# A change to a kernel

A Trainium2 kernel in raw Bass. Each change is traced through the code before it is run; then its result is given, and at the end why.

## The inputs

From the reference program:

~~~python
D_MODEL = 1024
BATCH = 1
SEQ = 512
DEPTH = 1
CTX_LEN = 256
GRID_W = 64
RET_W = D_MODEL // 2
RET_HEADS = 4
RET_HEAD_DIM = RET_W // RET_HEADS
FOURIER_W = D_MODEL - RET_W
FOURIER_GROUPS = 4
FOURIER_GROUP_DIM = FOURIER_W // FOURIER_GROUPS
MIX_W = RET_W + FOURIER_W
IN_W = 4 * RET_W + FOURIER_W
D_FF = ((8 * D_MODEL // 3 + 127) // 128) * 128
CONV_WIDTH = 3
CHUNK = 128
ROPE_BASE = 10000.0
NORM_EPS = 1e-6
N_MOD = 6
CONV_WIDTH_2 = D_MODEL // 2
CONV_KERNEL = 31
N_HEADS = 8
HEAD_DIM = 64
ATT_WIDTH = N_HEADS * HEAD_DIM
N_BRANCH = 2
D_FF_2 = -(-8 * D_MODEL // (3 * 256)) * 256
IN_COLS = 2 * CONV_WIDTH_2 + 3 * ATT_WIDTH + N_BRANCH * D_MODEL
Q_BLOCK = 128
EPS = 1e-6
_drawn_inputs = setup_inputs
def setup_inputs(seed=0):
    out = dict(first_inputs(seed))
    for name, value in second_inputs(seed + 1).items():
        if name != "x":
            out[name + "_2"] = value
    return out
def setup_inputs(seed=0):
    import zlib
    import numpy as np
    out = dict(_drawn_inputs(seed))
    spreads = {}
    factors = {'conv_b': 5.012,
     'pre_mix_g_2': 5.974,
     'post_mix_g_2': 6.766,
     'pre_ffn_g_2': 16.84,
     'post_ffn_g_2': 29.122,
     'conv_b_2': 8.0,
     'conv_ln_g_2': 29.369,
     'conv_ln_b_2': 28.141}
    for name, (base, spread) in spreads.items():
        noise = np.random.default_rng([zlib.crc32(name.encode()), seed]).standard_normal(out[name].shape)
        drawn = base * np.exp(spread * noise) if base else spread * noise
        out[name] = __import__('jax').numpy.asarray(drawn.astype(out[name].dtype))
    for name, factor in factors.items():
        out[name] = (out[name] * factor).astype(out[name].dtype)
    return out
~~~

## The kernel

This version passes the check below. Parts that the changes do not touch are left out, as marked.

~~~python
from contextlib import ExitStack
import numpy as np
import concourse.bass as bass
from concourse import mybir
P = 128
D, L, LC = 1024, 512, 256
KT = D // P
TT, TC = L // P, LC // P
HEADS, HD = 4, 128
RET = HEADS * HD
GROUPS = 4
FF = ((8 * D // 3 + 127) // 128) * 128
FT = FF // P
# ... lines 14 to 23 left out
C_UP = 15
C_DOWN = C_UP + FT
C_U = C_DOWN + 12
C_K2, C_V2, C_Q2, C_GATES = C_U + 4, C_U + 6, C_U + 8, C_U + 10
C_MERGE = C_GATES + 8
C_O = C_MERGE + 4
C_UP2 = C_O + 4
C_DOWN2 = C_UP2 + FT
# ... lines 32 to 68 left out
def build(nc, weights, ada, ada_later, x_t, ctx_t, vecs, rope, band, pos, csd, masks, sel, x_rows, gain_row, out):
    F, R = mybir.dt.float32, mybir.dt.float32r
    ALU, ACT = mybir.AluOpType, mybir.ActivationFunctionType
    mult, add, sub = ALU.mult, ALU.add, ALU.subtract
    stack = ExitStack()
    with stack:
        KB = 1024
# ... lines 76 to 113 left out
        U = base[0]
# ... lines 115 to 149 left out
        mixH, mixL = over("mixH", [P, KT, L], U + 32 * KB, R), over("mixL", [P, KT, L], U + 48 * KB, R)
        GH, GL = over("GH", [P, FT, L], U, R), over("GL", [P, FT, L], U + 44 * KB, R)
# ... lines 152 to 155 left out
        q2H, q2L = over("q2H", [P, 4, L], U + 16 * KB, R), over("q2L", [P, 4, L], U + 24 * KB, R)
# ... lines 157 to 176 left out
        bank = [stack.enter_context(nc.psum_tensor(f"bank{i}", [P, 512], F)) for i in range(8)]
# ... lines 178 to 221 left out
        def _(sp):
# ... lines 223 to 241 left out
            for c in range(3, C_U + 5):
                load_chunk(c)
            sp.dma_start(mask_in[:, :, :], masks).then_inc(s.mask_in, 16)
            for c in range(C_U + 5, N_CHUNKS):
# ... lines 246 to 252 left out
        def _(pool):
# ... lines 254 to 283 left out
        def _(act):
# ... lines 285 to 431 left out
            def mix_rounded(g):
                act.wait_ge(s.mix_sum, g + 1)
                A(mixH[:, 4 + g, :], mixF[:, g % 2, :], ACT.Copy).then_inc(s.mix_hi, 1)
# ... lines 435 to 439 left out
            def gate_hi(i):
                act.wait_ge(s.g_mul, i + 1)
                A(mixH[:, i, :], scratch[:, i % 2, :], ACT.Copy).then_inc(s.mix_hi, 1)
# ... lines 443 to 521 left out
            next_norm(1, C_UP)
            act.preload_act_table(ACT.Silu)
            for t in range(FT):
# ... lines 525 to 527 left out
                for x, tmp in enumerate((tA, tB)):
                    act.wait_ge(s.mm_done, done(C_UP + t, x, 2))
                    A(tmp[:, j, :], bank[2 * (t % 3) + x][:, :], ACT.Identity, bias=v("cb", x * FT + t),
                      scale=v("cw", 2 * FT + x * FT + t)).then_inc(s.conv_mid, 1)
                if t:
                    split_hi(C_UP + t + 2)
# ... lines 534 to 536 left out
                A(GH[:, t, :], tB[:, j, :], ACT.Copy).then_inc(s.ffn_hi, 1)
            down_phase(1, C_DOWN)
            next_norm(2, C_U)
            for i in range(4):
                if i in (1, 2):
                    split_hi(C_U + i + 2)
                act.wait_ge(s.mm_done, done(C_U + i, 1, 2))
# ... lines 544 to 640 left out
            next_norm(3, C_UP2)
            act.preload_act_table(ACT.Silu)
            for t in range(FT):
                j = t % 2
                if t:
                    split_hi(C_UP2 + t + 2)
                act.wait_ge(s.mm_done, done(C_UP2 + t, 0, 2))
# ... lines 648 to 651 left out
                A(GH[:, t, :], tB[:, j, :], ACT.Copy).then_inc(s.ffn_hi, 1)
# ... lines 653 to 665 left out
        def _(dve):
# ... lines 667 to 705 left out
            def ada_steps(n):
                for _ in range(n):
                    ada_step()
            mod_n = [0]
            def modulation(summed, a, b):
# ... lines 711 to 713 left out
                TT_(mod[:, a:b], bank[7][:, a:b], bias, add).then_inc(s.mod_read, 1)
                dve.wait_ge(s.mod_read, mod_n[0])
# ... lines 716 to 890 left out
            def unfold(g):
# ... lines 892 to 897 left out
                TT_(mixL[:, 4 + g, :], mixF[:, g % 2, :], mixH[:, 4 + g, :], sub).then_inc(s.mix_lo, 1)
            def gate(i):
# ... lines 900 to 902 left out
                TT_(mixL[:, i, :], scratch[:, i % 2, :], mixH[:, i, :], sub).then_inc(s.mix_lo, 1)
# ... lines 904 to 1037 left out
            out_phase(0, C_OUT, B_OUT, C_UP, (2, 1, 1, 0))
            assert ada_next[0] == STEPS_UP, ada_next
            for t in range(FT):
# ... lines 1041 to 1051 left out
                if t:
                    split_lo(C_UP + t + 2)
# ... lines 1054 to 1058 left out
                TT_(GL[:, t, :], tB[:, j, :], GH[:, t, :], sub).then_inc(s.ffn_lo, 1)
# ... lines 1060 to 1062 left out
            down_phase(1, C_DOWN, B_DOWN, C_U)
            assert ada_next[0] == STEPS, ada_next
            for i in range(4):
                if i in (1, 2):
                    split_lo(C_U + i + 2)
# ... lines 1068 to 1070 left out
            def conv_taps(count):
                for _ in range(count):
# ... lines 1073 to 1085 left out
            for c0, ready in ((C_K2, s.k2_hi), (C_V2, s.mm_done), (C_Q2, s.q2_hi)):
                for i in range(4):
# ... lines 1088 to 1100 left out
                    else:
                        ins = STT(q2L[:, i, :], bank[i][:, :], HD2 ** -0.5, q2H[:, i, :], mult, sub)
# ... lines 1103 to 1117 left out
            def head_pair(a):
# ... lines 1119 to 1121 left out
                TT_(q2L[:, a, :], bank[4 + a % 2][:, :], q2H[:, a, :], sub).then_inc(s.o2_lo, 1)
# ... lines 1123 to 1180 left out
            out_phase(2, C_O, B_O, C_UP2)
# ... lines 1182 to 1185 left out
            for t in range(FT):
                j = t % 2
                if t:
                    split_lo(C_UP2 + t + 2)
# ... lines 1190 to 1194 left out
                dve.wait_ge(s.mm_done, done(C_UP2 + t, 1, 2))
                TT_(tB[:, j, :], tA[:, j, :], bank[2 * (t % 3) + 1][:, :], mult).then_inc(s.bank_free, 2)
                dve.wait_ge(s.ffn_hi, FT + t + 1)
                TT_(GL[:, t, :], tB[:, j, :], GH[:, t, :], sub).then_inc(s.ffn_lo, 1)
# ... lines 1199 to 1216 left out
        def _(pe):
            mm = nc.tensor.matmul
            def mm3(o, lh, ll, rh, rl, start, stop, skip=False):
                mm(o, lh, rh, start=start, stop=False, skip_group_check=skip)
                mm(o, lh, rl, start=False, stop=False, skip_group_check=skip)
                return mm(o, ll, rh, start=False, stop=stop, skip_group_check=skip)
            def have(c):
                pe.wait_ge(s.lo_done, c + 1)
            def wblock(c, k, a, b):
                slot = c % SLOTS
                return WH[:, slot, 256 * k + a:256 * k + b], WL[:, slot, 256 * k + a:256 * k + b]
            def project(o, c, n, src_h, src_l, ks, start=True, stop=True, ready=None):
                for x, (kb, k) in enumerate(ks):
                    if ready is not None:
                        pe.wait_ge(ready[0], ready[1] + x + 1)
                    wh, wl = wblock(c, kb, P * n, P * n + P)
                    ins = mm3(o, wh, wl, src_h[:, k, :], src_l[:, k, :], start and x == 0, stop and x == len(ks) - 1)
                return ins
            def project_pair(c, src_h, src_l, ks, ready, of):
                for x, (kb, k) in enumerate(ks):
                    pe.wait_ge(ready[0], ready[1] + x + 1)
                    for n in range(2):
                        wh, wl = wblock(c, kb, P * n, P * n + P)
# ... lines 1240 to 1243 left out
            def mod_sum(first, groups):
                pe.wait_ge(s.ada_read, KT * (first + groups))
                for q in range(4):
                    at = 32 * first + q
                    ins = mm(bank[7][32 * q:32 * q + 32, KT * first:KT * (first + groups)], selT[:, :],
# ... lines 1249 to 1252 left out
            def token_sums(b, src, start, stop):
                for q in range(4):
                    ins = mm(bank[b][32 * q:32 * q + 32, 0:P], ones[:, 0:32], src[:, P * q:P * q + P], start=start,
                             stop=stop, skip_group_check=True)
                return ins
            def spread(b, src):
                for q in range(4):
                    ins = mm(bank[b][:, P * q:P * q + P], lift[:, q:q + 1].to_broadcast([P, P]), src[:, :], start=True,
                             stop=True, skip_group_check=True)
                return ins
            def turn(c):
                pe.wait_ge(s.mod0_row, c + 1)
                for j in range(2):
                    ins = mm(bank[2 + c % 2][:, 2 * j:2 * j + 2], m0row[:, c % 2, P * j:P * j + P], selT[:, 0:2],
                             start=True, stop=True, skip_group_check=True)
                ins.then_inc(s.mod0_done, 1)
            for c in range(ADA_FIRST + 2):
                if c < ADA_FIRST:
                    pe.wait_ge(adaf_in[c], 16)
                    for k in range(KT):
                        q = 32 * (k % 4)
                        ins = mm(bank[6 + c % 2][q:q + 32, 0:256], csil_pair[:, k, :], adaf[:, c, 256 * k:256 * k + 256],
                                 start=(k < 4), stop=(k >= 4), skip_group_check=True)
                    ins.then_inc(s.mod0_sum, 1)
                if c == 0:
                    pe.wait_ge(s.sq_used, KT - 1)
                    mm(bank[5][:, :], ones[:, :], sqacc[:, :], start=True, stop=True).then_inc(s.stat_done, 1)
                    token_sums(4, sqacc[:, :], True, True).then_inc(s.xsum_done, 1)
                    pe.wait_ge(s.sel_in, 16)
                if c == 2:
                    have(0)
                for n in range(2):
                    if c >= 2:
                        k = c - 2
                        pe.wait_ge(s.h_lo, k + 1)
                        wh, wl = wblock(0, k, P * n, P * n + P)
# ... lines 1289 to 1294 left out
            for k in range(KT):
                if k == 4:
                    have(1)
                for n in range(2):
                    wh, wl = wblock(1, k, P * n, P * n + P)
# ... lines 1300 to 1302 left out
                if k == 5:
                    pe.wait_ge(s.sq_used, 2 * (KT - 1))
                    pe.wait_ge(s.sxx_ready, 1)
                    mm(bank[4][:, 0:LC], ones[:, :], csqacc[:, :], start=True, stop=True).then_inc(s.stat_done, 1)
            for p in range(2):
                slot, c = 0, C_KV + 2 * p
                have(c)
# ... lines 1310 to 1327 left out
                for tt in range(TC):
                    for k in range(KT):
                        pe.wait_ge(s.hc_lo, k + 1)
                        wh, wl = wblock(c, k, 0, 256)
# ... lines 1332 to 1335 left out
                have(c)
                for b in range(3):
# ... lines 1338 to 1345 left out
                    for half in range(2):
                        hh, hl = (hH, hL) if b < 2 else (hcH, hcL)
                        tt = 2 * b + half if b < 2 else half
                        for k in range(KT):
                            wh, wl = wblock(c, k, 0, 256)
# ... lines 1351 to 1354 left out
            def o_stat(h):
# ... lines 1356 to 1358 left out
                mm(bank[1][:, :], ones[:, :], scratch[:, 1, :], start=True, stop=True).then_inc(s.ostat_done, 1)
            pe.wait_ge(s.kc_lo, 4)
            for i in range(TT * HEADS + 2):
# ... lines 1362 to 1375 left out
                if i >= 2:
# ... lines 1377 to 1381 left out
                    mm(bank[6 if h % 2 == 0 else 0][:, :], vF[:, j, hs], aF[:, (i - 2) % 4, :], start=(j == 0),
                       stop=(j == TT - 1)).then_inc(s.pv_done, 1)
                if i == 2 or TT <= i < TT * HEADS and i % TT == 0:
                    h = i // TT
                    if h:
                        pe.wait_ge(s.cross_read, h)
                    else:
                        pe.wait_ge(s.state_lo, 2)
                    for d in range(2):
                        ins = mm3(bank[2 + d][:, :], sH[:, d, h, :], sL[:, d, h, :], qH[:, h, :], qL[:, h, :],
                                  True, True)
                    ins.then_inc(s.cross_done, 1)
                if TT <= i < TT * HEADS and i % TT == 3:
                    o_stat(i // TT - 1)
            mod_sum(0, 1)
            def f_tile(i):
                if i % 2 == 0:
                    have(C_F + i // 2)
                if i >= 2:
                    pe.wait_ge(s.f_sum, i - 1)
                else:
                    pe.wait_ge(s.cross_read, HEADS)
                project(bank[2 + i % 2][:, :], C_F + i // 2, i % 2, hH, hL, ALL).then_inc(s.mm_done, step(i % 2, 2))
            def features(g):
                pe.wait_ge(s.f_lo, g + 1)
                if g >= 2:
                    pe.wait_ge(s.fc_lo, g - 1)
                for part in range(2):
                    for half in range(2):
                        at = slice(HALF * part + P * half, HALF * part + P * half + P)
                        ws = slice(P * part, P * part + P)
                        ins = mm3(bank[4 + g % 2][:, at], fH[:, g, at], fL[:, g, at], csdH[:, ws], csdL[:, ws],
                                  True, True, True)
                ins.then_inc(s.fc_done, 1)
            def tokens(g):
                slot = C_DFT % SLOTS
                pe.wait_ge(s.fc_lo, g + 1)
                if g >= 2:
                    pe.wait_ge(s.mix_sum, g - 1)
                even = bank[6 if g % 2 == 0 else 2]
                odd = bank[7 if g % 2 == 0 else 3]
                mm3(even[:, 300:302], csdH[:, 0:P], csdL[:, 0:P], fH[:, g, HALF:HALF + 2], fL[:, g, HALF:HALF + 2],
                    True, True, True)
                for part, o in enumerate((even, odd)):
                    for st in range(2):
                        at = slice(HALF * part + P * st, HALF * part + P * st + P)
                        ws = slice(FOLD * (2 * st + part), FOLD * (2 * st + part + 1))
                        ins = mm3(o[:, 0:FOLD], fcH[:, g % 2, at], fcL[:, g % 2, at], WH[:, slot, ws], WL[:, slot, ws],
                                  st == 0, st == 1, True)
                ins.then_inc(*((s.dft_done, 1) if g < GROUPS - 1 else (s.mm_done, 16)))
            def g_tile(i):
                if i % 2 == 0:
                    have(C_G[i // 2])
                if i >= 2:
                    pe.wait_ge(s.g_silu, i - 1)
                project(bank[i % 2][:, :], C_G[i // 2], i % 2, hH, hL, ALL).then_inc(s.mm_done, step(i % 2, 2))
            f_tile(0)
            o_stat(HEADS - 1)
            f_tile(1)
            f_tile(2)
            pe.wait_ge(s.csd_lo, 1)
            features(0)
            f_tile(3)
            features(1)
            have(C_DFT)
            pe.wait_ge(s.o_sum, HEADS)
            pe.wait_ge(s.mod_read, 1)
            tokens(0)
            pe.wait_ge(s.oroot_ready, HEADS)
            g_tile(0)
            features(2)
            features(3)
            pe.wait_ge(s.f_sum, GROUPS)
            tokens(1)
            g_tile(1)
            tokens(2)
            tokens(3)
            g_tile(2)
            g_tile(3)
            def early_stats(m):
                pe.wait_ge(s.sq_added, 6 * m + 6)
                token_sums(4, sums[m][:, 0, :], True, False)
                if m < 3:
# ... lines 1465 to 1484 stand in the diff
                    pe.wait_ge(s.h_hi, at + k + 1)
                    for j in range(2):
                        for x in range(2):
                            wh, wl = wblock(c + j, k, P * x, P * x + P)
                            o = bank[banks[j] + x][:, :]
                            mm(o, wh, hH[:, k, :], start=(k == 0), stop=False)
                            mm(o, wl, hH[:, k, :], start=False, stop=False)
                    pe.wait_ge(s.h_lo, at + k + 1)
                    for j in range(2):
                        for x in range(2):
                            wh, wl = wblock(c + j, k, P * x, P * x + P)
                            ins = mm(bank[banks[j] + x][:, :], wh, hL[:, k, :], start=False, stop=(k == KT - 1))
                            if k == KT - 1:
                                ins.then_inc(s.mm_done, step(x, 2))
            def third(c, bank0, m):
                for k in range(KT):
                    if k == 6:
                        have(c)
                    elif k % 2 == 0:
                        pe.wait_ge(s.lo_part, 3 * m + k // 2 + 1)
                    for x in range(2):
                        wh, wl = wblock(c, k, P * x, P * x + P)
                        ins = mm3(bank[bank0 + x][:, :], wh, wl, hH[:, k, :], hL[:, k, :], k == 0, k == KT - 1)
                        if k == KT - 1:
                            ins.then_inc(s.mm_done, step(x, 2))
            def free(t):
                pe.wait_ge(s.bank_free, t - 3)
            def out_phase(m, c0, free0, src_h, src_l, ready, order=ALL):
                for p in range(4):
                    have(c0 + p)
                    for n in range(2):
                        t = 2 * p + n
                        if m == 0 and t == KT - 1:
                            mod_sum(1, 2)
                        if free0 + t >= 4:
                            free(free0 + t)
                        else:
                            pe.wait_ge(s.g_silu, 4)
                        if t == KT - 1:
                            project(bank[3][:, :], c0 + p, n, src_h, src_l, order[:-1], True, False)
                            early_stats(m)
                            project(bank[3][:, :], c0 + p, n, src_h, src_l, order[-1:], False, True)\
                                .then_inc(s.mm_done, step(n, 2))
                        elif p:
                            project(bank[t % 4][:, :], c0 + p, n, src_h, src_l, order).then_inc(s.mm_done, step(n, 2))
                    if p == 0:
                        project_pair(c0, src_h, src_l, order, ready, 2)
                late_stats(m)
            def down_phase(m, c0, free0, tiles_before):
                for p in range(4):
                    for j in range(3):
                        c = c0 + 3 * p + j
                        have(c)
                        ks = [(k, 8 * j + k) for k in range(min(8, FT - 8 * j))]
                        for n in range(2):
                            t = 2 * p + n
                            o = bank[Y_BANKS[m][t % 4]][:, :]
                            if j == 0:
                                free(free0 + t)
                            last = j == 2 and t == KT - 1
                            if last:
                                project(o, c, n, GH, GL, ks[:-1], False, False)
                                early_stats(m)
                            ins = project(o, c, n, GH, GL, ks[-1:] if last else ks, j == 0, j == 2,
                                          ready=(s.ffn_lo, tiles_before + 8 * j) if p == 0 and n == 0 else None)
                            if j == 2:
                                ins.then_inc(s.mm_done, step(n, 2))
                            elif n == 1:
                                ins.then_inc(s.mm_done, 16)
                        if m == 1 and 3 * p + j == 3:
                            mod_sum(5, 1)
                late_stats(m)
            out_phase(0, C_OUT, B_OUT, mixH, mixL, (s.mix_lo, 0), [(k, k) for k in MIX_ORDER])
            pe.wait_ge(s.bank_free, B_UP)
            lead(C_UP, (0, 2), KT)
            third(C_UP + 2, 4, 0)
            for t in range(3, FT):
                have(C_UP + t)
                for x in range(2):
                    pe.wait_ge(s.bank_free, B_UP + 2 * (t - 3) + x + 1)
                    project(bank[2 * (t % 3) + x][:, :], C_UP + t, x, hH, hL, ALL).then_inc(s.mm_done, step(x, 2))
# ... lines 1566 to 1568 left out
            lead(C_U, U_BANKS, 2 * KT)
            third(C_U + 2, U_BANKS[2], 1)
            have(C_U + 3)
            pe.wait_ge(s.bank_free, B_U + 4)
            for x in range(2):
                project(bank[U_BANKS[3] + x][:, :], C_U + 3, x, hH, hL, ALL).then_inc(s.mm_done, step(x, 2))
            def tiles_of(c0, free0):
                for i in range(4):
                    c, n = c0 + i // 2, i % 2
                    if n == 0:
                        have(c)
# ... lines 1580 to 1582 left out
            for part in range(2):
                c, slot = C_V2 + part, (C_V2 + part) % SLOTS
                have(c)
# ... lines 1586 to 1598 left out
            def gate_free(q):
                if q == 1:
                    pe.wait_ge(s.mod_read, 6)
# ... lines 1602 to 1611 left out
            def gate_half():
# ... lines 1613 to 1615 left out
                if part == 0:
                    if i % 2 == 0:
                        have(C_GATES + i // 2)
# ... lines 1619 to 1621 left out
                if part:
                    ins.then_inc(s.mm_done, step(i % 2, 2))
                    if i in (11, 13):
                        gate_free(q + 1)
                        pe.wait_ge(s.ln_part, 3 if i == 11 else 6)
                        mm(bank[6 + (q + 1) % 2][:, :], ones[:, :], lnsq[:, 0, :], start=True, stop=True)\
                            .then_inc(s.lnstat_done, 1)
            def scores(p):
# ... lines 1630 to 1638 left out
                for n, (kx, qx) in enumerate(((k2H, q2H), (k2H, q2L), (k2L, q2H))):
                    for e in range(2):
                        r = slice(64 * e, 64 * e + 64)
                        mm(bank[2 * (p % 2) + e][:, 0:w], kx[r, a, ks], qx[r, a, qs], start=(n == 0), stop=False,
                           skip_group_check=True)
                for e in range(2):
                    mm(bank[2 * (p % 2) + e][:, 0:P], maskR[:, 0, :], maskR[:, 1, :], start=False, stop=True,
                       skip_group_check=True).then_inc(s.z_done, 1)
            def arguments(p):
                x = p % 4
                for e in range(2):
                    pe.wait_ge(s.sp_lo, 2 * p + e + 1)
                    for y in range(x + 1):
# ... lines 1652 to 1654 left out
                        mm(o, lhs, spH[:, e, at:at + wy], start=False, stop=False, skip_group_check=True)
                        ins = mm(o, lhs, spL[:, e, at:at + wy], start=False, stop=(y == x), skip_group_check=True)
                    ins.then_inc(s.arg_done, 1)
            def values(p):
                a, x = divmod(p, 4)
                w = P * (x + 1)
                for e in range(2):
# ... lines 1662 to 1665 left out
                    mm(bank[4 + a % 2][r, L - w:L], v2F[:, 3 - x, P * a + 64 * e:P * a + 64 * e + 64], atF[:, e, 0:w],
# ... lines 1667 to 1682 left out
            for p in range(4):
                have(C_MERGE + p)
                for x, y in ((0, 1), (1, 1), (0, 0), (1, 0)) if p == 0 else ((0, 1), (0, 0), (1, 1), (1, 0)):
                    if 2 * p + x >= 2:
                        free(B_MERGE + 4 * p + 2 * x + 1)
                    src = (cH, cL) if y == 0 else (q2H, q2L)
# ... lines 1689 to 1695 left out
            lead(C_UP2, (0, 2), 3 * KT)
            third(C_UP2 + 2, 4, 2)
            for t in range(3, FT):
                have(C_UP2 + t)
                for x in range(2):
                    pe.wait_ge(s.bank_free, B_UP2 + 2 * (t - 3) + x + 1)
                    project(bank[2 * (t % 3) + x][:, :], C_UP2 + t, x, hH, hL, ALL).then_inc(s.mm_done, step(x, 2))
            def rows(q, t, half, first, last):
                at = slice(P * t, P * t + P)
                o = bank[2 * t + half][:, :]
                for kk in range(2):
# ... lines 1707 to 1709 left out
                    ins = mm3(o, GH[:, k, at], GL[:, k, at], wh, wl, first and kk == 0, last and kk == 1)
                return ins
            Q = FT // 2
            for q in range(Q - 2):
                have(C_DOWN2 + q)
# ... lines 1715 to 1721 left out
            have(C_DOWN2 + Q - 1)
# ... lines 1723 to 1732 left out
def weight_stream(w_in, w_out, w_up, w_down, w_in2, w_conv, w_att, w_o, w_ffn_in, w_ffn_out, dft):
# ... lines 1734 to 1744 left out
    for p in range(4):
# ... lines 1746 to 1749 left out
        put(C_U + p, w_in2, [col(p), col(4 + p)])
# ... lines 1751 to 1755 left out
    for t in range(FT):
        put(C_UP + t, w_up, [col(t), col(FT + t)])
        put(C_UP2 + t, w_ffn_in, [col(t), col(FT + t)])
# ... lines 1759 to 1820 left out
~~~

## The check

Each version is built for the chip and then run in the instruction-level simulator with its race detector on. The run must end, and the outputs must be finite and agree with the reference within bounds. A version can fail by a data race, a semaphore race, a deadlock, NaN or inf, wrong values, a read of memory that it has not written, or a refusal by the build. The simulator fills memory that was never written with NaN and refuses most reads of bytes that still belong to an earlier tile.

## Change 1, to the kernel above

~~~diff
--- before.py
+++ after.py
@@ -1465,20 +1465,31 @@
                     token_sums(5, sums[m][:, 1, :], True, False)
                     pe.wait_ge(s.xy_added, 6 * m + 6)
                     token_sums(6, sums[m][:, 2, :], True, False)
+            def keep_running(m, times):
+                c, still = ((C_UP, mixH[:, 7, :]), (C_U, GH[:, 10, :]), (C_UP2, q2L[:, 3, :]))[m]
+                for _ in range(times):
+                    mm(bank[7][:, :], wblock(c, 0, 0, P)[0], still, start=True, stop=True)
             def late_stats(m):
+                have((C_UP, C_U, C_UP2)[m])
+                pe.wait_ge(s.mod_read, (2, 5, 6)[m])
+                keep_running(m, 2)
                 pe.wait_ge(s.yy_ready, (m + 1) * KT)
                 token_sums(4, odd_sq[m][:, 0, :], False, True).then_inc(s.ystat_done, 1)
                 if m < 3:
                     pe.wait_ge(s.zz_ready, (m + 1) * KT)
                     token_sums(5, odd_sq[m][:, 1, :], False, True).then_inc(s.zstat_done, 1)
+                    keep_running(m, 3)
                     pe.wait_ge(s.xy_ready, (m + 1) * KT)
                     token_sums(6, last_xy[m][:, :], False, True).then_inc(s.xystat_done, 1)
                 pe.wait_ge(s.const_set, 9)
                 pe.wait_ge(s.root_ready, m + 1)
                 spread(4, yroot).then_inc(s.y_spread, 1)
                 if m < 3:
+                    keep_running(m, 4)
+                if m < 3:
                     pe.wait_ge(s.xroot_ready, m + 2)
                     spread(5, xroot).then_inc(s.x_spread, 1)
+                    keep_running(m, 5)
             def lead(c, banks, at):
                 have(c + 1)
                 for k in range(KT):
~~~

### Trace

1. Hunk inventory. There is one hunk, on the tensor queue.
   - New `keep_running(m, times)`: full 512-column matmuls into `bank[7]`. The stationary operand is the first 128 columns of chunk `C_UP`, `C_U` or `C_UP2`; the moving operand is `mixH[:, 7, :]`, `GH[:, 10, :]` or `q2L[:, 3, :]`. It has no increment.
   - The head of `late_stats` gains `have(...)`, a wait `mod_read >= (2, 5, 6)[m]`, and two such matmuls.
   - Runs of 3 and 4 follow between the sums and spreads, and one of 5 after the last spread, under `m < 3`.

2. Are the operands legal? `mixH`, `q2L` and `GH` are declared `R`. `wblock(...)[0]` is the `WH` half, `[P, 128]`, as `project` uses it. The output is `[P, 512]` F, 2 KiB, exactly one bank. `start=True, stop=True` opens and closes each group at once, and every tensor is under its existing name.

3. Can a `start=True` in bank 7 damage the open sums? `token_sums(4/5/6, ..., True, False)` leaves groups open in banks 4, 5 and 6. The Trainium skill (PSUM) confines the clear of a `first_mm` to the bank written, so bank 7's clears never touch them. The `spread` matmuls stay in banks 4 and 5.

4. Are the weights there? `have(C_UP)` waits `lo_done >= 16`; the low part is formed from the high part, so `WH` is complete. The slot cannot be refilled yet, because `lead(C_UP, ...)` reads that same chunk after `late_stats`. The same holds for `C_U` and `C_UP2`.

5. Could the earlier `have` deadlock? Before, `lead` asked `have(c + 1)` only after the spreads; now chunk c is needed before `ystat_done`. The vector loop starts at `split_lo(C_UP + t + 2)` with t = 1, so C_UP to C_UP+2 are split earlier, around `out_phase(0, C_OUT, B_OUT, C_UP, ...)`, which takes `C_UP` as an argument. Its body is left out. The load needs a slot freed by an older chunk. No cycle shows in the printed lines.

6. Moving operand, m = 0. `mixH[:, 7, :]` is g = 3 of `mix_rounded`. `project_pair` waits `mix_lo` up to 8, and each `mix_lo` follows its `mixH`, so it is written. It lies at U + 46 to 48 KB, the bytes of `GL[:, 1, :]`. That write needs tile 1 of the up phase, whose matmuls come after `late_stats` in the tensor queue, and the Trainium skill (TensorE) keeps matmuls in program order. The overwrite is therefore ordered.

7. m = 1. FT = 22, so `GH[:, 10, :]` exists, at U + 20 to 22 KB. The first down pass waits `ffn_lo` through 22, covering tile 10. Those bytes are also `q2H[:, 2, :]`, filled from `C_Q2`, whose matmuls come after `lead(C_U, ...)`. Whether another left-out overlay covers the bytes sooner is not shown.

8. m = 2. `q2L[:, 3, :]` is at U + 30 to 32 KB. `head_pair(3)` writes it, and the merge reads it as `src = ... (q2H, q2L)`. The next holder seen is `GH[:, 15, :]` of the second feed-forward, after `C_UP2 + 15`. The call for m = 2 is in left-out lines.

9. Who else reads bank 7? For m = 0, `tokens(0)` and `tokens(2)` wrote it; their readers precede `mix_sum`, then `mix_lo`, already awaited. `mod_sum(0, 1)` gives reading 1 and `mod_sum(1, 2)`, at t = 7 of `out_phase`, gives reading 2. The wait `>= 2` covers both if each sum has one `modulation` call.

10. For m = 1 the last visible sum is `mod_sum(5, 1)`, at 3p + j = 3. Is 5 its reading? Groups 3 and 4 are summed in left-out lines. Taken singly they give 3 and 4, so group 5 gives 5. `gate_free(1)` waits 6 for bank 7, so a sixth reading exists, consistent with a later sum. Were groups 3 and 4 summed together and read in one `modulation` call, group 5 would be reading 4 and the wait for 5 might hang; the lines do not decide this. A reading placed by the vector engine after `ystat_done` would also hang, and that placement is unseen.

11. For m = 2, the wait for 6 was already passed at the gates. Gate and norm statistics in bank 7 feed the merge's inputs, which the merge awaits. The exact reads are left out.

12. Indexing: a call with m = 3 would overrun the three-tuples. The printed calls pass 0 and 1 through the two phase functions, and the second feed-forward uses `rows` instead. Nothing reads the dummy products: the next user of bank 7 writes it afresh, in queue order.

13. Weighing. No printed line gives a failure. The riskiest access is the write to `bank[7]` beside `modulation`'s reads, closed by `pe.wait_ge(s.mod_read, (2, 5, 6)[m])`. The residual risk is a hang on that count, or a race if it is one low. The forecast is a pass.

Verdict before the run: it passes the check (chance of passing: 73 in 100).

### Result

The version passed the check. It also gave the right result on a Trainium2 chip.

## Why change 1 passed

A near version failed with a data race:

~~~text
PsumBankConflict: PSUM bank conflict (core 0): PE WRITE(bank7) and the earlier DVE READ(bank7) both use PSUM bank 7, partitions 0-31, and nothing orders them: the earlier instruction is DVE instruction #292 and engine PE is only synchronized with DVE instructions through #290.
Prior Instruction I-2831 : DVE TensorTensor wait:S[mod_summed]>=2 out=[dt.float32@mod_61_set+8:[[80, 128], [1, 16]]] in=[dt.float32@bank7_set+8:[[512, 128], [1, 16]], dt.float32@vec_49_set+48:[[508, 128], [1, 16]]] op=AluOpType.add  update:S[mod_read]++1
[cut]
~~~

From that version to this one:

~~~diff
--- before.py
+++ after.py
@@ -1472,4 +1472,5 @@
             def late_stats(m):
                 have((C_UP, C_U, C_UP2)[m])
+                pe.wait_ge(s.mod_read, (2, 5, 6)[m])
                 keep_running(m, 2)
                 pe.wait_ge(s.yy_ready, (m + 1) * KT)
~~~

The easiest break is `bank[7]`. In the m = 0 run, `mod_sum(1, 2)` is issued at t = 7 of `out_phase`, and the vector engine then adds the result with `TT_(mod[:, a:b], bank[7][:, a:b], bias, add).then_inc(s.mod_read, 1)`. The dummy matmuls in `late_stats` write all 512 columns of that bank soon after. Nothing else printed there makes the tensor queue wait for that read.

`pe.wait_ge(s.mod_read, (2, 5, 6)[m])` closes it. The near version lacks only this line, so `keep_running(m, 2)` ran straight after `have(...)`.

Its message names DVE instruction #292, I-2831, waiting on `mod_summed>=2` and reading bank7 from column 8, 16 columns wide. That is `KT * 1` to `KT * 3`, the sum of `mod_sum(1, 2)`. The tensor engine was synchronized only through #290. The writer has no id in the printed part of the message. The kernel without the dummy matmuls passed, and the change only adds them and waits, so the writer is one of them, likely the first at m = 0.

The rule comes from the message and from the Trainium skill (PSUM): two engines in one bank and quadrant must be ordered. The 5 and 6 in the tuple are for the later calls; whether those would also fail without the wait is not run. The chip's right result was reported separately.

The trace in hindsight. The forecast was right. Steps 9 and 13 decided it: the wait for reading 2 holds back the first write to `bank[7]`, and the near version shows that exact read unordered.

One statement in step 12 is wrong, without effect on the verdict: it says that the printed calls pass 0 and 1. On the tensor queue only `out_phase(0, C_OUT, ...)` is printed; `down_phase(1, ...)` is printed for the scalar and vector queues, and the vector queue also prints `out_phase(2, C_O, B_O, C_UP2)`. The recounts agree: FT = 22, `mixH[:, 7, :]` at U + 46 to 48 KB, `GH[:, 10, :]` at U + 20 to 22 KB, and `have(C_UP)` as 16.

Steps 5, 7, 8, 10 and 11 rested partly on left-out lines. So did step 9 for the readers after `tokens`, and step 12 for the flags of later users of the bank. The pass settles that this build does not hang on counts 5 and 6, and that no conflict, overrun of the tuples or unwritten operand was met. An ordered overwrite of a moving operand would not show in the outputs, because nothing reads the dummy products. It does not print which reading 5 is.

To carry over. When filler matmuls are added into a PSUM bank that another engine reads, find that engine's last read issued before each filler, and check that the tensor queue's waits cover that very read.
